# A change to a kernel

A Trainium2 kernel in raw Bass. Each change is traced through the code before it is run; then its result is given, and at the end why.

## The inputs

From the reference program:

~~~python
D_MODEL = 1024
BATCH = 1
SEQ = 512
DEPTH = 1
HEAD_DIM = 64
A_HEADS = 6
A_BRANCHES = ((128, 1), (512, 4), (2048, 16))
B_HEADS = 4
B_KEY_DIM = 32
B_VAL_DIM = 64
B_GATE_RANK = 16
B_GATE_TAU = 16.0
B_CHUNK = 16
C_HEADS = 6
C_BLOCK = 256
C_TOPK = 3
C_QCHUNK = 16
REL_BUCKETS = 32
REL_MAX_DIST = 2048
D_FF = 4 * D_MODEL
EPS = 1e-6
NEG_INF = -1e30
A_WIDTH = A_HEADS * HEAD_DIM
B_QK = B_HEADS * B_KEY_DIM
B_WIDTH = B_HEADS * B_VAL_DIM
C_WIDTH = C_HEADS * HEAD_DIM
MIX_WIDTH = A_WIDTH + B_WIDTH + C_WIDTH
IN_SIZES = (A_WIDTH, A_WIDTH, A_WIDTH, B_QK, B_QK, B_WIDTH, B_WIDTH, B_GATE_RANK, C_WIDTH, C_WIDTH, C_WIDTH)
IN_WIDTH = sum(IN_SIZES)
DEPTH_2 = 2
CTX_LEN = 256
GRID_W = 64
FOURIER_GROUPS = 4
FOURIER_GD = 64
FOURIER_W = FOURIER_GROUPS * FOURIER_GD
ATT_HEADS = 8
ATT_KV_HEADS = 2
ATT_GROUP = ATT_HEADS // ATT_KV_HEADS
ATT_W = ATT_HEADS * HEAD_DIM
ATT_KV_W = ATT_KV_HEADS * HEAD_DIM
HG_HEADS = 4
HG_DK = 64
HG_DV = 64
HG_W = HG_HEADS * HG_DK
def setup_inputs(seed=0):
    out = dict(first_inputs(seed))
    for name, value in second_inputs(seed + 1).items():
        if name != "x":
            out[name + "_2"] = value
    return out
def setup_inputs(seed=0):
    import zlib
    import numpy as np
    out = dict(_drawn_inputs(seed))
    spreads = {}
    factors = {'norm1_w': 2.951,
     'gla_b_a': 3.081,
     'gla_norm_w': 6.65,
     'q_norm_2': 8.0,
     'k_norm_2': 8.0,
     'hg_norm_2': 7.691,
     'final_norm_2': 2.707}
    for name, (base, spread) in spreads.items():
        noise = np.random.default_rng([zlib.crc32(name.encode()), seed]).standard_normal(out[name].shape)
        drawn = base * np.exp(spread * noise) if base else spread * noise
        out[name] = __import__('jax').numpy.asarray(drawn.astype(out[name].dtype))
    for name, factor in factors.items():
        out[name] = (out[name] * factor).astype(out[name].dtype)
    return out
~~~

## The kernel

This version passes the check below. Parts that the changes do not touch are left out, as marked.

~~~python
import math
from contextlib import ExitStack
import numpy as np
import concourse.bass as bass
from concourse import mybir
F32 = mybir.dt.float32
F32R = mybir.dt.float32r
I32 = mybir.dt.int32
ALU = mybir.AluOpType
ACT = mybir.ActivationFunctionType
AX = mybir.AxisListType
P = 128
# ... lines 13 to 22 left out
HD = 64
# ... lines 24 to 30 left out
LAYERS = 2
# ... lines 32 to 36 left out
CH = 32
# ... lines 38 to 90 left out
        for w, row, kt, c0, ncol, _ in panels:
# ... lines 92 to 112 left out
def blocks_kernel(nc, dram, out_t):
# ... lines 114 to 138 left out
    with ExitStack() as ctx:
# ... lines 140 to 150 left out
        class Signal:
            def __init__(self, handle, base=0, tally=None):
                self.sem, self.base, self.tally = handle, base, [0] if tally is None else tally
# ... lines 154 to 160 left out
        x, _ = put("x", [P, KT, SEQ])
# ... lines 162 to 164 left out
        w_lo, _ = put("w_lo", [P, 2, KT, PW], F32R)
# ... lines 166 to 175 left out
        cols, _ = put("cols", [P, NCOLS])
        ident, _ = put("ident", [P, P])
        ones, _ = put("ones", [P, P])
        head_mean, _ = put("head_mean", [P, P])
        ones_r, _ = put("ones_r", [P, P], F32R)
        masks, _ = put("masks", [P, 2, CH], I32)
        reset, _ = put("reset", [P, TOK])
        mods, _ = put("mods", [P, LAYERS, 48, 2])
# ... lines 184 to 186 left out
        small, _ = put("small", [P, 160])
        lbs, _ = put("lbs", [P, LAYERS, 2, 2, 2])
# ... lines 189 to 220 left out
        def scan_room(tag, at_, H, T, att_at=None):
# ... lines 222 to 243 left out
            if att_at is not None:
# ... lines 245 to 267 left out
        PS = [ctx.enter_context(nc.psum_tensor(f"PS{i}", [P, 1024], F32)) for i in range(4)]
# ... lines 269 to 275 left out
        s_four_tables = [sem(f"fourier_tables_loaded{l}") for l in range(LAYERS)]
# ... lines 277 to 299 left out
        v_step = sem("dve_step")
# ... lines 301 to 322 left out
        third_of_in2 = {where[f"in2_{l}"][2]: l for l in range(LAYERS)}
        s_rope_tables = [sem(f"rotary_tables_loaded{l}") for l in range(LAYERS)]
        after_scans = {where[f"out2_{l}"][0]: l + 1 for l in range(LAYERS)}
        s_free = sem("scan_room_free")
        job_of = {}
# ... lines 328 to 330 left out
        for n, (i, j) in enumerate(jobs):
            job_of.setdefault(i, []).append(n)
# ... lines 333 to 348 left out
        sums_of, sums_after = {("norm", 0): PS[3], ("norm", 2): PS[0]}, {}
        norm_ends = {job_of[where[name][-1] if stream[where[name][-1]][0] != "ada" else where[name][-2]][-1]: norms
                     for name, norms in (("out1", [("norm", 1)]), ("ff1_3", [("norm", 3), ("final", 0)]),
                                         ("out2_0", [("norm", 4)]), ("ff2_0_2", [("norm", 5)]),
                                         ("out2_1", [("norm", 6)]), ("ff2_1_2", [("norm", 7)]))}
        turn_of, owner = 0, {}
        for n, (i, j) in enumerate(jobs):
            slot_of.append(turn_of % (2 if stream[i][0].startswith("w_in2") else 4))
            before_in.append(owner.get(slot_of[-1]))
            owner[slot_of[-1]] = n
            turn_of = slot_of[-1] + 1
            for st in norm_ends.get(n, ()):
                sums_of[st] = PS[turn_of % 4]
                sums_after[st] = owner.pop(turn_of % 4)
                turn_of += 1
        def slot(n):
            return PS[slot_of[n]]
        closed_by = {mains[rank[i] + 1]: i for i in opening}
        halves_until = {i: n + 1 for n, i in enumerate(sorted(opening)) if stream[i][0] == "w_in_values"}
        def opened_of(i):
            return job_of[mains[rank[i] + 1]][0:4 if stream[i][0] == "w_in_values" else 2]
# ... lines 370 to 380 left out
        def _(sp):
# ... lines 382 to 384 left out
            for n, panel in enumerate(stream):
                if n == 1:
                    for dst, name in ((onehot, "onehot"), (rel, "rel"), (bias_add, "bias_add"), (ident, "ident"),
# ... lines 388 to 397 left out
                if n in third_of_in2:
                    l = third_of_in2[n]
                    sp.wait_ge(s_acc.sem, s_acc.at(job_of[where[f"in2_{l}"][0]][0]))
# ... lines 401 to 429 left out
        def made(kind, i, name):
            if kind == "norm":
                parts = 2 if i in (4, 5) else 1
                return {"root": parts, "done": KT * (i == 7), "squared": KT, "summed": 1,
                        "added": KT - 2}.get(name, KT * parts * (i != 7))
            if kind == "final":
                return {"squared": KT, "added": KT - 2}.get(name, 1)
            if kind == "scan":
                return {"zps": i == 0, "z": i == 0, "keys": 4 * (i > 0), "f": 4 * (i > 0), "cleared": 1 + (i > 0)}.get(name, 1 if i == 0 else 4)
            if kind == "read":
                return {"means": 2, "root": 2, "product": 2, "written": int(i == 0)}.get(name, 1)
            if kind == "mix":
                return KT
            if kind == "att":
# ... lines 444 to 446 left out
                return {"scores": units, "max": units, "negated": 0 if i else 2 * n,
                        "diag": 0 if i else 2 * n, "turned": 2 * len(plan["steps"]), "biased": 0 if i else 2 * len(plan["steps"]), "exp": 2 * len(plan["steps"]),
                        "values": len(plan["steps"]), "added": 2 * (len(plan["steps"]) - (2 if i else 1) * n), "shift": int(i > 0),
                        "rounded": sum(len(g["rounds"]) for g in plan["groups"]), "strip": 16 * 12 * (i == 0)}.get(name, n)
            if kind == "four":
                nt = NX if i == LAYERS - 1 else NT
                return {"feat": nt, "f_tok": nt}.get(name, 2)
            if kind == "early":
                units, n = len(att2[i]["units"]), len(att2[i]["groups"])
                return {"swapped": 1, "k_copied": 1, "cleared": 2, "rounded": 8, "scores": units, "max": units,
                        "negated": n, "rows": 1, "floored": 4}.get(name, 5)
# ... lines 458 to 463 left out
        def norm_plan(kind, l=0):
# ... lines 465 to 468 left out
            own = "x" if l == LAYERS - 1 else "xc"
# ... lines 470 to 508 left out
        def norm_act(a, st, parts, vec, then=None):
# ... lines 510 to 524 left out
            if vec is None:
                return
            for n, (src, own, dst, c) in enumerate(parts_of(parts)):
                for k in range(KT):
# ... lines 529 to 531 left out
                    if n == 0 and k == 1 and then is not None:
# ... lines 533 to 560 left out
                done = local(st, "done") if st[0] == "norm" else v_step
                r = rstd if st[0] == "norm" else final_root
                nc.vector.scalar_tensor_tensor(x[:, k, :], x[:, k, :], col(name, k), r[:, 0:SEQ],
                                                    ALU.mult, ALU.mult).then_inc(done.sem, 1)
                v.wait_ge(done.sem, done.up())
        def operand(i):
            return (hid_hi, hid_lo) if stream[i][0].startswith(("w_ff2", "w_down")) else (a_hi, a_lo)
        hid_jobs = {}
        count = 0
        for i in mains:
            if any(j[2] in ("relu2", "up") for j in stream[i][5]):
                count += len(stream[i][5])
# ... lines 573 to 578 stand in the diff
            if name in norm:
                return local(("norm", norm[name]), "low")
            if name.startswith("out"):
                return mixed(name)
            return None
        def pass_tick(beside, n=1):
            for _ in range(n):
                if beside is not None:
                    next(beside, None)
        def gemm_pe(p, name, norms=(), beside=None):
            for i in where[name]:
                if i in summed:
# ... lines 591 to 600 left out
                def product(n, k, only=None):
                    kind, idx, writer, tile, parts = jobs[n][1]
                    ps = slot(n)
                    if b_hi is hid_hi and n == job_of[i][0]:
                        hidden = local(("hid", 0), "low")
                        p.wait_ge(hidden.sem, hidden.at(hid_jobs[i] - kt + k + 1))
                    for t, (wv, av) in enumerate(((hi, b_hi), (hi, b_lo), (lo, b_hi))):
                        first, last = k == 0 and t == 0, k == kt - 1 and t == 2
                        for src, own, dst, c in parts_of(only or parts):
                            mm = p.matmul(ps[:, dst], wv[:, k, idx * P:(idx + 1) * P], av[:, k, dst],
# ... lines 611 to 615 left out
                def half_product(n, part):
                    ps, idx = slot(n), jobs[n][1][1]
                    place = (m if i in opening else m - 1 + part) % 2
                    both = [compact(buf, place, kt, ncol) for buf in (w_hi, w_lo)]
                    for k in range(kt):
                        for t, (wv, av) in enumerate(((both[0], b_hi), (both[0], b_lo), (both[1], b_hi))):
                            mm = p.matmul(ps[:, 0:ncol], av[:, kt * part + k, idx * P:(idx + 1) * P], wv[:, k, :],
# ... lines 623 to 625 left out
                def slot_free(n):
                    if before_in[n] is not None:
# ... lines 628 to 630 left out
                    for n in opened_of(i):
                        slot_free(n)
                        mm = half_product(n, 0)
                    if name == "in1":
                        mm.then_inc(s_half.sem, 1)
                    continue
                if jobs[job_of[i][0]][1][0] == "tok":
                    for n in job_of[i]:
                        if n not in opened_of(closed_by[i]):
                            slot_free(n)
                            half_product(n, 0)
                        half_product(n, 1).then_inc(s_acc.sem, 1)
# ... lines 643 to 648 stand in the diff
                    for k in range(kt):
                        p.wait_ge(rising.sem, rising.at(k + 1))
                        for n in job_of[i]:
                            product(n, k)
                elif rising is not None:
                    parts = jobs[job_of[i][0]][1][4]
                    sides = "cx" if name == "in2_0" else parts
                    last_part = sides[-1]
                    for n in job_of[i]:
                        slot_free(n)
                    for turn, side in enumerate(sides):
                        ready = local(("norm", 2), "low") if name == "in2_0" and side == "c" else rising
                        at_ = KT * turn if ready is rising and name != "in2_0" else 0
                        for k in range(kt):
                            p.wait_ge(ready.sem, ready.at(at_ + k + 1))
                            for n in job_of[i]:
                                product(n, k, side)
                elif name == "in2_1" and i == where[name][1]:
                    last_part = "c"
                    for n in job_of[i]:
                        slot_free(n)
                        for k in range(kt):
                            product(n, k, "x")
                        for k in range(kt):
                            p.wait_ge(arriving(name).sem, arriving(name).at(KT + k + 1))
                            product(n, k, "c")
                else:
                    for n in job_of[i]:
# ... lines 677 to 683 left out
            if beside is not None:
                run(beside)
        ADA_ROWS, ADA_COLS = PS[2][:, 512:512 + PW], PS[3][:, 512:528]
# ... lines 687 to 756 left out
        def act_split(a, m):
# ... lines 758 to 762 left out
            if m >= 2:
# ... lines 764 to 766 left out
                else:
                    done = job_of[mains[m - 1] if before in opening else before][-1]
# ... lines 769 to 771 left out
        later_split = [rank[where[name][0]] for name in ("out1", "out2_0", "out2_1")]
        def gemm_act(a, name, norms=(), beside=None, context=None):
# ... lines 774 to 776 left out
            for i in where[name]:
# ... lines 778 to 785 left out
                for n in job_of.get(i, ()):
                    kind, idx, writer, tile, parts = jobs[n][1]
                    ps = slot(n)
# ... lines 789 to 796 left out
                    if context is not None:
                        pass_tick(context, 1 if n == job_of[i][0] and i == where[name][0] else 0 if i == where[name][0] else KT)
# ... lines 799 to 801 left out
                    if writer == "proj":
                        dst = (proj1 if first_block else proj)[:, tile, span(parts)]
                        scale = 1.0
                        if first_block and (tile < 3 or 11 <= tile < 14):
                            scale = HD ** -0.5
# ... lines 807 to 809 left out
                        nc.scalar.activation(dst, ps[:, span(parts)], ACT.Silu if gate else ACT.Copy, scale=scale).then_inc(s_fa.sem, 1)
# ... lines 811 to 813 left out
                    elif writer == "tok":
                        dst = (tok1 if first_block else tok2)[:, idx, tile:tile + ncol]
                        nc.scalar.activation(dst, ps[:, 0:ncol], ACT.Copy).then_inc(s_fa.sem, 1)
                        a.wait_ge(s_fa.sem, s_fa.up())
                    elif writer == "gate":
                        if hid_count(n) > 0:
                            a.wait_ge(s_relu.sem, s_relu.at(hid_count(n)))
                        nc.scalar.activation(sq[:, tile % 2, span(parts)], ps[:, span(parts)], ACT.Silu).then_inc(s_silu.sem, 1)
# ... lines 822 to 827 left out
            if beside is not None:
# ... lines 829 to 839 left out
        def gemm_dve(v, name, l=0, norms=()):
            late = None
            for i in where[name] + [None]:
                if late is not None and (i is None or i in ada_rank):
                    ada_dve(v, late)
                    late = None
                if i is None:
# ... lines 847 to 853 left out
                for n in job_of.get(i, ()):
# ... lines 855 to 861 left out
                    ps = slot(n)
                    pp = parts_of(parts)
                    sp_ = span(parts)
                    if writer.startswith("resid"):
                        for q, (dst, own, src, c) in enumerate(pp):
                            tell = s_fd if q == len(pp) - 1 else v_step
                            if writer == "resid":
                                nc.vector.tensor_tensor(dst[:, tile, own], ps[:, src], dst[:, tile, own], ALU.add).then_inc(tell.sem, 1)
                                v.wait_ge(tell.sem, tell.up())
                            else:
                                o = (16 if writer == "resid_a" else 40) + tile
                                nc.vector.scalar_tensor_tensor(dst[:, tile, own], ps[:, src], mods[:, l, o, c:c + 1],
# ... lines 874 to 878 left out
                    if writer == "relu2":
                        nc.vector.tensor_scalar(sq[:, 0, sp_], ps[:, sp_], 0.0, None, ALU.max).then_inc(v_step.sem, 1)
# ... lines 881 to 883 left out
                    else:
                        if silu_index[n - 2] + 1 > 0:
                            v.wait_ge(s_silu.sem, s_silu.at(silu_index[n - 2] + 1))
                        nc.vector.tensor_tensor(tmp[:, h % 2, sp_], ps[:, sp_], sq[:, tile % 2, sp_], ALU.mult).then_inc(s_relu.sem, 1)
# ... lines 888 to 895 left out
        def attention_plan(which, l=0):
            groups = []
            if which == "first":
                for half in range(2):
                    for pair in range(3):
                        heads = []
                        qt, kt_, v0 = (0, 3, 0) if half == 0 else (11, 14, 640)
                        for h in (2 * pair, 2 * pair + 1):
                            rows = slice(HD * (h % 2), HD * (h % 2) + HD)
                            vcol = slice(v0 + HD * h, v0 + HD * h + HD)
                            heads.append(dict(rows=rows, strip=6 * half + h,
                                              q=proj1[rows, qt + pair, :], k=proj1[rows, kt_ + pair, :],
                                              q_r=a_hi[rows, pair + 5 * half, :], k_r=a_lo[rows, pair + 5 * half, :],
                                              v=[tok1[:, t, vcol] for t in range(NX)]))
                        tile = pair + 5 * half
                        groups.append(dict(heads=heads, nq=NX, c0=0, keys=list(range(NX)), causal=True, tile=tile,
# ... lines 912 to 915 left out
            else:
                for part in range(1 if l == LAYERS - 1 else 2):
                    for pair in range(4):
                        heads = []
                        for h in (2 * pair, 2 * pair + 1):
                            kv = h // 4
                            rows = slice(HD * (h % 2), HD * (h % 2) + HD)
                            own = h % 2 == kv
                            heads.append(dict(rows=rows, strip=None,
                                              q=proj[rows, 2 + pair, :],
                                              k=proj[rows, 6, :] if own else k_swap[rows, :],
                                              v=[tok2[:, t, HD * kv:HD * kv + HD] for t in range(NT)]))
                        groups.append(dict(heads=heads, nq=NX if part == 0 else NT - NX, c0=0 if part == 0 else SEQ,
# ... lines 929 to 957 left out
            for s in range(len(steps) + 1):
                for k in (2 * s + 1, 2 * s + 2):
                    for u in units_at.get(k, []):
# ... lines 961 to 967 left out
        def scores_ps(plan, u):
            if u < plan["end_unit"][0]:
                return PS[u % 4 // 2][:, 512 * (u % 2):512 * (u % 2) + 512]
            return PS[1][:, 512:1024]
        def turned_ps(n):
            return PS[0][:, 512 * (n % 2):512 * (n % 2) + 512]
        def values_ps(plan, g):
            half = 0 if plan["causal"] else g % 2
            return PS[1][:, 512 * half:512 * half + 512]
        def sums_ps(plan, g):
            half = 1 if plan["causal"] else (g + 1) % 2
            return PS[1][:, 512 * half:512 * half + 512]
# ... lines 980 to 1002 left out
        def att_pe(p, st, plan, end=1.0):
# ... lines 1004 to 1006 left out
            def bank_free(key):
                before = plan["bank"][key]
                if before is None:
# ... lines 1010 to 1014 left out
            def scores(u):
                g, h, i, part = units[u]
                grp = groups[g]
                hd = grp["heads"][h]
# ... lines 1019 to 1024 left out
                ps = scores_ps(plan, u)
# ... lines 1026 to 1029 left out
                p.matmul(ps[:, 0:n], hd["q_r"][:, c:c + P], hd["k_r"][:, k0:k0 + n], start=True, stop=True).then_inc(S("scores").sem, 1)
            def turned(s):
# ... lines 1032 to 1036 left out
                for h in range(2):
# ... lines 1038 to 1040 left out
                    hd = grp["heads"][h]
                    p.matmul(turned_ps(m)[:, lo:n], hd["k"][:, P * j:P * (j + 1)],
                             hd["q"][:, grp["c0"] + lo:grp["c0"] + n], start=True, stop=False)
                for h in range(2):
                    ps = turned_ps(2 * s + h)
# ... lines 1046 to 1049 left out
                    if causal:
                        mm = p.matmul(ps[:, lo:n], ones_r[:], bdiag1[g % 2][:, h, lo:n], start=False, stop=True)
                    else:
                        r0 = 64 * (g % 2) + 32 * h
                        mm = p.matmul(ps[:, lo:n], ones_r[r0:r0 + grp["nq"], :], shift[r0:r0 + grp["nq"], g // 2, lo:n],
                                      start=False, stop=True)
                    mm.then_inc(S("turned").sem, 1)
            def values(s):
# ... lines 1058 to 1065 left out
                for h in range(2):
                    hd = grp["heads"][h]
                    mm = p.matmul(values_ps(plan, g)[hd["rows"], lo:n], hd["v"][j], exps(plan, s, h, lo, n), start=first, stop=last)
                mm.then_inc(S("values").sem, 1)
            def sums(g):
                grp = groups[g]
                n = P * grp["nq"]
                if causal:
                    bank_free(("sum", g))
                elif g >= 1:
                    p.wait_ge(S("weighted").sem, S("weighted").at(g))
                p.wait_ge(S("added").sem, S("added").at(adds_to(plan, plan["end_step"][g] - 1)))
                s = plan["end_step"][g] - 1
                for part in range(1 if causal else 2):
                    for h in range(2):
                        src = acc(plan, g, h) if part == 0 else pt[:, s % 2, h, :]
# ... lines 1082 to 1087 stand in the diff
            for s in range(att_ticks(plan)):
                if s > len(steps):
# ... lines 1090 to 1095 stand in the diff
                if s >= 1:
                    values(s - 1)
                if s < len(steps):
                    for u in plan["units_at"][2 * s + 2]:
                        scores(u)
                if s >= 1 and steps[s - 1][3]:
                    sums(steps[s - 1][0])
                yield att_pos(plan, end, s + 1)
        def att_dve(v, st, plan, end=1.0):
            S = lambda n: local(st, n)
            groups, units, steps = plan["groups"], plan["units"], plan["steps"]
            causal = plan["causal"]
            def maximum(u):
# ... lines 1109 to 1113 left out
                ps = scores_ps(plan, u)
                head = grp["heads"][h]["strip"]
                v.wait_ge(S("strip").sem, S("strip").at(16 * (4 if head < 4 else 2 * (head // 2) + 2)))
                n = P * (i + 1)
                nc.vector.tensor_tensor_reduce(junk[:, 0:n], ps[:, 0:n], strips[:, head % 4, SEQ - n:SEQ],
# ... lines 1119 to 1122 left out
            def biases(s):
                g, j, first, last = steps[s]
                lo, n = P * j, P * groups[g]["nq"]
                for h in range(2):
                    ps = turned_ps(2 * s + h)[:, lo:n]
                    head = groups[g]["heads"][h]["strip"]
                    v.wait_ge(S("turned").sem, S("turned").at(2 * s + h + 1))
                    nc.vector.tensor_tensor(ps, ps, strips[:, head % 4, SEQ - (n - lo):SEQ][:, ::-1], ALU.add).then_inc(S("biased").sem, 1)
# ... lines 1131 to 1133 left out
            for s in range(att_ticks(plan)):
# ... lines 1135 to 1142 left out
                if s >= late and s - late < len(steps) and steps[s - late][3] and not (s - late == len(steps) - 1 and late == 3):
# ... lines 1144 to 1146 left out
                    nc.vector.tensor_tensor(groups[g]["out"], values_ps(plan, g)[:, 0:n], inverse[:, 0:n], ALU.mult).then_inc(S("weighted").sem, 1)
                yield att_pos(plan, end, s + 1)
        def att_pool(pool, st, plan, end=1.0):
# ... lines 1150 to 1189 left out
        def att_act(a, st, plan, end=1.0):
# ... lines 1191 to 1227 left out
            for s in range(att_ticks(plan)):
                if not causal and s >= 2 and s - 2 < len(steps) and steps[s - 2][3]:
                    inverses(steps[s - 2][0])
                if s < len(steps):
# ... lines 1232 to 1237 left out
                    if causal and last and g + 2 < len(groups):
                        a.wait_ge(S("max").sem, S("max").at(plan["end_unit"][g]))
                        for hd in groups[g + 2]["heads"]:
# ... lines 1241 to 1250 left out
        class Scan:
            def __init__(self, kind, back=False, l=0):
                self.back = back
                self.gla = kind == "gla"
                self.l = l
                self.dk = 32 if self.gla else HD
                self.H = 1 if self.gla else 2
                self.R = 4 if self.gla else 2
                self.T = SEQ if self.gla else TOK
                self.nt = self.T // P
                self.n_out = NX if self.gla or l == LAYERS - 1 else NT
                self.own = P * self.n_out
                fwd = list(range(NX)) if self.gla else [4, 5, 0, 1, 2, 3]
                tiles = [5, 4, 3, 2, 1, 0] if back else fwd
                self.chain = [4 * t + j for t in tiles for j in (range(3, -1, -1) if back else range(4))]
                self.room = room1 if self.gla else room2
                self.scale = 1.0 / 16.0 if self.gla else (-1.0 if l == 0 else 1.0)
                self.cap = EXP_CAP / abs(self.scale)
            def buf(self, name, u=0, n=None):
                return self.room[name][:, u * self.T:u * self.T + (self.T if n is None else n)]
            def log_f(self, u, shift=0):
                return self.room["lf_pad"][:, 16 - shift + u * self.T:16 - shift + (u + 1) * self.T]
            def q(self, u):
                return proj1[:, 6, :] if self.gla else proj[:, 11 + u, :]
            def k(self, u):
                return proj1[:, 7, :] if self.gla else proj[:, (9 if self.back else 7) + u, :]
            def v(self, t, head):
                return tok1[:, t, 384 + HD * head:384 + HD * head + HD] if self.gla else tok2[:, t, P + HD * head:P + HD * head + HD]
            def out(self, w):
                return proj1[:, 6 + w, :] if self.gla else proj[:, 7 + w, :]
            def rows(self, r):
                return slice(self.dk * r, self.dk * r + self.dk)
            def att(self):
                return self.room["att" if self.gla else f"att{int(self.back)}"]
            def parity(self, name, q):
                return self.room[name if self.gla else f"{name}{q % 2}"]
        def blocks(t, b):
            return t.rearrange("p (g b) -> p g b", b=b)
        def bank(i):
            return PS[2 + i // 2][:, 512 * (i % 2):512 * (i % 2) + 512]
# ... lines 1291 to 1297 left out
        def scan_dve(v, st, ss):
# ... lines 1299 to 1301 left out
            def step(n, k):
# ... lines 1303 to 1305 left out
                if k == 0:
                    if s.gla:
# ... lines 1308 to 1314 left out
                if k == 1:
                    v.wait_ge(S("log").sem, S("log").at(n + 1))
                    if s.gla:
# ... lines 1318 to 1329 left out
                if k == 2:
                    if not s.gla:
# ... lines 1332 to 1374 left out
                if k == 7:
# ... lines 1376 to 1382 left out
                    for r in range(s.R):
# ... lines 1384 to 1386 left out
                        if tell is v_step:
                            v_step.up()
                if k in (8, 9):
                    states = blocks(s.room["states"][:], HD)
# ... lines 1391 to 1399 left out
                    for i in range((k - 8) * m, min(len(links), (k - 7) * m)):
                        a_, b_ = links[i]
                        tell = S("states") if i == len(links) - 1 else v_step
                        nc.vector.scalar_tensor_tensor(states[:, b_, :], states[:, a_, :], s.room[f"decay{n % 2}"][:, a_:a_ + 1],
                                                       bank(a_ % 4)[:, a_ // 4 * HD:a_ // 4 * HD + HD], ALU.mult, ALU.add).then_inc(tell.sem, 1)
                        if tell is v_step:
                            v.wait_ge(v_step.sem, v_step.up())
                if k == 11:
                    v.wait_ge(S("outputs").sem, S("outputs").at(n + 1))
                    for w in range(s.R // 2):
                        dst = s.out(u + w)[:, 0:s.own].rearrange("p (t j c) -> p j t c", j=4, c=CH)
                        for j in range(4):
# ... lines 1412 to 1417 left out
                            if tell is v_step:
# ... lines 1419 to 1427 left out
            gain = (lambda h: col("gla_norm", h)) if s.gla else (lambda h: col("hgn", s.l))
            silu = (lambda h: proj1[:, 8 + h, :]) if s.gla else (lambda h: proj[:, 13 + h, 0:own])
            for k in range(READ_TICKS):
                if k >= 3:
# ... lines 1432 to 1438 left out
                    tell = v_step if h == 0 else R("written") if s.gla else s_free
                    nc.vector.tensor_tensor(s.out(h)[:, 0:own], w, silu(h), ALU.mult).then_inc(tell.sem, 1)
                    if tell is v_step:
                        v_step.up()
                yield (ticks + k + 1) / (ticks + READ_TICKS)
        def scan_act(a, st, ss):
# ... lines 1445 to 1447 left out
            def step(n, k):
# ... lines 1449 to 1451 left out
                if k == 0:
                    if s.gla:
# ... lines 1454 to 1491 left out
                if k == 7:
# ... lines 1493 to 1495 left out
                    nc.scalar.activation(s.room["k_tok"][:], PS[3][:, 0:s.T], ACT.Copy).then_inc(S("k_tok").sem, 1)
# ... lines 1497 to 1504 left out
            for k in range(READ_TICKS):
# ... lines 1506 to 1512 left out
                if k in (1, 2):
# ... lines 1514 to 1516 left out
                    nc.scalar.activation(w, PS[2 + h][:, 0:own], ACT.Ln, bias=eps).then_inc(a_step.sem, 1)
# ... lines 1518 to 1522 left out
        def scan_pe(p, st, ss):
# ... lines 1524 to 1526 left out
            def step(n, k):
                s, u = hs[n]
                room = s.room
                if k == 0 and s.gla:
                    p.wait_ge(s_wa2.sem, 16)
                    p.matmul(bank(0)[:, 0:SEQ], w_a2[:], proj1[0:B_RANK, 10, :], start=True, stop=True).then_inc(S("zps").sem, 1)
                if k == 6:
# ... lines 1534 to 1538 left out
                    for what, lo, hi in order:
                        for t in range(s.n_out):
                            for j in range(4):
                                c0 = P * t + CH * j
                                h0 = c0 // 2
                                for r in range(s.R):
                                    rows = s.rows(r)
                                    if what == "cross":
                                        if s.back:
                                            mm = p.matmul(bank(r)[CH * j:CH * j + CH, CH * t:CH * t + SUB], kx[rows, c0:c0 + CH],
                                                          q16[rows, h0:h0 + SUB], start=True, stop=True)
                                        else:
                                            mm = p.matmul(bank(r)[CH * j:CH * j + SUB, CH * t + SUB:CH * t + CH], kx[rows, c0:c0 + SUB],
                                                          q16[rows, h0:h0 + SUB], start=True, stop=True)
                                    elif what == "left":
                                        mm = p.matmul(bank(r)[CH * j:CH * j + SUB, CH * t:CH * t + SUB], kb[rows, c0:c0 + SUB],
                                                      qb[rows, c0:c0 + SUB], start=True, stop=True)
                                    else:
                                        mm = p.matmul(bank(r)[CH * j:CH * j + CH, CH * t + lo:CH * t + hi], kb[rows, c0:c0 + CH],
                                                      qb[rows, c0 + lo:c0 + hi], start=True, stop=True)
                    mm.then_inc(S("scores").sem, 1)
                if k == 7:
                    p.wait_ge(S("inter").sem, S("inter").at(n + 1))
                    if s.gla:
                        p.wait_ge(S("masked").sem, S("masked").at(n + 1))
                    for t in range(s.nt):
                        mm = p.transpose(PS[3][:, P * t:P * t + P], room["ko"][:, P * t:P * t + P], ident[:])
                    mm.then_inc(S("turned").sem, 1)
                if k == 8:
                    p.wait_ge(S("k_tok").sem, S("k_tok").at(n + 1))
                    p.wait_ge(S("masked").sem, S("masked").at(n + 1))
                    for t in range(s.nt):
                        for j in range(4):
                            rows = slice(CH * j, CH * j + CH)
                            for r in range(s.R):
                                mm = p.matmul(bank(j)[s.rows(r), HD * t:HD * t + HD],
                                              room["k_tok"][rows, P * t + s.dk * r:P * t + s.dk * r + s.dk],
# ... lines 1576 to 1581 stand in the diff
                    for t in range(s.n_out):
                        for j in range(4):
                            rows = slice(CH * j, CH * j + CH)
                            for r in range(s.R):
                                o = (r // 2) * s.own // 4 + CH * t
                                mm = p.matmul(bank(j)[HD * (r % 2):HD * (r % 2) + HD, o:o + CH], s.v(t, s.R * u + r)[rows, :],
                                              att[rows, r * s.nt * CH + CH * t:r * s.nt * CH + CH * t + CH],
                                              start=t == 0 and r < 2, stop=False)
                    def incoming(t, j, r, close):
                        o = (r // 2) * s.own // 4 + CH * t
                        c0 = P * t + CH * j
                        return p.matmul(bank(j)[HD * (r % 2):HD * (r % 2) + HD, o:o + CH], states[s.rows(r), 4 * t + j, :],
                                        qi[s.rows(r), c0:c0 + CH], start=False, stop=close)
                    if s.gla:
# ... lines 1596 to 1619 left out
            for k in range(READ_TICKS):
                if k == 1:
                    p.wait_ge(R("squared").sem, R("squared").at(1))
                    for h in range(2):
                        for lo in range(0, own, 512):
                            hi = min(own, lo + 512)
                            mm = p.matmul(PS[2 + h][:, lo:hi], head_mean[:], s.room["qb" if h == 0 else "kb"][:, lo:hi], start=True, stop=True)
                        mm.then_inc(R("means").sem, 1)
                yield (ticks + k + 1) / (ticks + READ_TICKS)
        def mix_source(i, k):
            if i == 0:
                return proj1[:, (0, 1, 2, 6, 7, 11, 12, 13)[k], :]
            return proj[:, (0, 1, 2, 3, 4, 5, 7, 8)[k], 0:SEQ if i == LAYERS else TOK]
# ... lines 1633 to 1666 left out
        def four_pe(p, st, l):
            S = lambda n: local(st, n)
            nt = NX if l == LAYERS - 1 else NT
            weighted = local(("att", 1 + l), "weighted")
            p.wait_ge(s_four_tables[l].sem, 64)
            p.wait_ge(weighted.sem, weighted.at(len(att2[l]["groups"])))
            for t in range(NT):
                if t < nt:
                    if t >= 2:
                        p.wait_ge(S("f_tok").sem, S("f_tok").at(t - 1))
                    for h in range(2):
                        mm = p.matmul(PS[t % 2][:, h * 256:(h + 1) * 256], proj[:, h, t * P:(t + 1) * P], f_feat[:],
# ... lines 1679 to 1682 left out
            for h in range(2):
                for c in range(2):
                    for t in range(NX):
                        mm = p.matmul(PS[h][:, 0:SEQ], f_tok[:, t, 256 * h + P * c:256 * h + P * c + P],
                                      f_tab[:, 4 * c + t, :], start=c == 0 and t == 0, stop=c == 1 and t == NX - 1)
                if nt > NX:
                    for c in range(2):
                        for t in range(2):
                            mm = p.matmul(PS[h][:, SEQ:TOK], f_tok[:, NX + t, 256 * h + P * c:256 * h + P * c + P],
# ... lines 1692 to 1696 left out
            for m in range(2):
                for lo in range(0, n, 512):
                    hi = min(n, lo + 512)
                    for h in range(2):
                        mm = p.matmul(PS[m][:, lo:hi], w_four[:, h, m * P:(m + 1) * P], f_z[:, h, lo:hi],
# ... lines 1702 to 1705 left out
        def four_act(a, st, l):
            S = lambda n: local(st, n)
            nt = NX if l == LAYERS - 1 else NT
            n = nt * P
            for t in range(NT):
                if t < nt:
                    a.wait_ge(S("feat").sem, S("feat").at(t + 1))
                    nc.scalar.activation(f_tok[:, t, :], PS[t % 2][:, 0:512], ACT.Copy).then_inc(S("f_tok").sem, 1)
                yield four_pos(t)
            for h in range(2):
                a.wait_ge(S("z").sem, S("z").at(h + 1))
                nc.scalar.activation(f_z[:, h, 0:n], PS[h][:, 0:n], ACT.Copy).then_inc(S("f_z").sem, 1)
# ... lines 1718 to 1721 left out
            for m in range(2):
                a.wait_ge(S("mixed").sem, S("mixed").at(m + 1))
                nc.scalar.activation(proj[:, m, 0:n], PS[m][:, 0:n], ACT.Copy).then_inc(S("mixed_out").sem, 1)
# ... lines 1725 to 1733 left out
        def rope_cols(j, l):
            return SEQ if l == LAYERS - 1 and ROPE_TILES[j] != 6 else TOK
# ... lines 1736 to 1749 left out
        def early_pe(p, l):
# ... lines 1751 to 1754 left out
            for tick in range(early_ticks(l)):
                for j, tile in enumerate(ROPE_TILES):
                    n = rope_cols(j, l)
                    if tick == ROPE_AT[j] + 2:
# ... lines 1759 to 1763 left out
                        for lo in range(0, n, 512):
                            hi = min(n, lo + 512)
                            mm = p.matmul(PS[2][:, lo:hi], head_mean[:], r_sq[:, lo:hi], start=True, stop=True)
                        mm.then_inc(S("means").sem, 1)
                    if tick == ROPE_AT[j] + 5:
# ... lines 1769 to 1771 left out
                        p.matmul(PS[2][:, 0:SEQ], turn[:], proj[:, tile, 0:SEQ], start=True, stop=True).then_inc(S("quarter").sem, 1)
                if tick == SWAP_AT:
                    p.wait_ge(S("rotated").sem, S("rotated").at(2))
                    for lo, hi in ((0, 512), (512, TOK)):
                        mm = p.matmul(PS[2][:, lo:hi], swap[:], proj[:, 6, lo:hi], start=True, stop=True)
                    mm.then_inc(S("swapped").sem, 1)
                u = unit_at(tick, l)
                if u is not None:
# ... lines 1780 to 1787 left out
                    for h in range(2):
                        mm = p.matmul(PS[3][:, 512 * h:512 * h + n], q_round[grp["tile"] - 2][:, c:c + P], k_round[:, h, k0:k0 + n],
                                      start=True, stop=True)
                    mm.then_inc(S("scores").sem, 1)
                if tick == early_ticks(l) - 1:
                    p.wait_ge(S("negated").sem, S("negated").at(len(plan["groups"])))
                    for g in range(len(plan["groups"])):
                        for h in range(2):
                            r0, o = 64 * (g % 2) + 32 * h, 64 + 8 * g + 4 * h
                            mm = p.matmul(PS[3][r0:r0 + 32, P * (g // 2):P * (g // 2) + P], small[:, o:o + 32], ident[:],
                                          start=True, stop=True)
                    mm.then_inc(S("rows").sem, 1)
                yield
        def early_act(a, l):
# ... lines 1802 to 1804 left out
            for tick in range(early_ticks(l)):
                for j, tile in enumerate(ROPE_TILES):
# ... lines 1807 to 1811 left out
                    if tick == ROPE_AT[j] + 3:
# ... lines 1813 to 1815 left out
                        nc.scalar.activation(r_std[:, 0:n], PS[2][:, 0:n], ACT.Ln, bias=eps).then_inc(a_step.sem, 1)
# ... lines 1817 to 1823 left out
                    if tick == ROPE_AT[j] + 9:
                        if tile == 6:
                            a.wait_ge(S("swapped").sem, S("swapped").at(1))
                            nc.scalar.activation(k_swap[:], PS[2][:, 0:TOK], ACT.Copy).then_inc(S("k_copied").sem, 1)
                            a.wait_ge(S("cleared").sem, S("cleared").at(2))
                            nc.scalar.activation(k_round[0:HD, 0, :], proj[0:HD, 6, :], ACT.Copy).then_inc(S("rounded").sem, 1)
                            a.wait_ge(S("k_copied").sem, S("k_copied").at(1))
                            nc.scalar.activation(k_round[HD:P, 1, :], k_swap[HD:P, :], ACT.Copy).then_inc(S("rounded").sem, 1)
# ... lines 1832 to 1834 left out
                if tick == second_keys_tick(l):
                    a.wait_ge(S("scores").sem, S("scores").at(first_of_second_keys(l)))
                    nc.scalar.activation(k_round[0:HD, 0, :], k_swap[0:HD, :], ACT.Copy).then_inc(S("rounded").sem, 1)
                    nc.scalar.activation(k_round[HD:P, 1, :], proj[HD:P, 6, :], ACT.Copy).then_inc(S("rounded").sem, 1)
                yield
        def early_dve(v, l):
# ... lines 1841 to 1843 left out
            def maximum(u):
# ... lines 1845 to 1849 left out
                nc.vector.tensor_reduce(both[:, :, 2 * i + part], PS[3].rearrange("p (h c) -> p h c", c=512)[:, :, 0:n], AX.X,
# ... lines 1851 to 1859 left out
            nc.vector.memset(k_round[HD:P, 0, :].bitcast(F32), 0.0).then_inc(S("cleared").sem, 1)
            nc.vector.memset(k_round[0:HD, 1, :].bitcast(F32), 0.0).then_inc(S("cleared").sem, 1)
            v.wait_ge(s_rope_tables[l].sem, 64)
            for tick in range(early_ticks(l)):
                for j, tile in enumerate(ROPE_TILES):
# ... lines 1865 to 1876 left out
                    if tick == ROPE_AT[j] + 6:
                        v.wait_ge(S("quarter").sem, S("quarter").at(j + 1))
                        nc.vector.tensor_tensor(r_tmp[:], PS[2][:, 0:SEQ], r_sin[:], ALU.mult).then_inc(S("sines").sem, 1)
# ... lines 1880 to 1885 left out
                if u is not None:
                    maximum(u)
                yield
        def shift_dve(v, l):
# ... lines 1890 to 1892 left out
            v.wait_ge(S("rows").sem, S("rows").at(1))
            o = COLS["sel"][0]
            own_tile = cols[:, o:o + 4].unsqueeze(1).unsqueeze(3).to_broadcast([P, n, 4, P])
            rows = PS[3][:, 0:P * n].rearrange("p (g q) -> p g q", q=P).unsqueeze(2).to_broadcast([P, n, 4, P])
            nc.vector.tensor_tensor(shift[:, 0:n, :].rearrange("p g (i q) -> p g i q", q=P), rows, own_tile,
                                    ALU.mult).then_inc(made_.sem, 1)
        qn_scaled = small[:, 44:46]
        gla = Scan("gla")
        scans = [[Scan("hg", back=b, l=l) for b in (False, True)] for l in range(LAYERS)]
        att1 = attention_plan("first")
        att2 = [attention_plan("second", l) for l in range(LAYERS)]
# ... lines 1904 to 2010 left out
        def _(dve):
# ... lines 2012 to 2034 left out
            nc.vector.tensor_scalar(qn_scaled, cols[:, COLS["qn"][0]:COLS["qn"][0] + 2], HD ** -0.5, None, ALU.mult).then_inc(v_step.sem, 1)
# ... lines 2036 to 2183 left out
~~~

## The check

Each version is built for the chip and then run in the instruction-level simulator with its race detector on. The run must end, and the outputs must be finite and agree with the reference within bounds. A version can fail by a data race, a semaphore race, a deadlock, NaN or inf, wrong values, a read of memory that it has not written, or a refusal by the build. The simulator fills memory that was never written with NaN and refuses most reads of bytes that still belong to an earlier tile.

## Change 1, to the kernel above

~~~diff
--- before.py
+++ after.py
@@ -573,6 +573,11 @@
             hid_jobs[i] = count
         def mixed(name):
             return local(("mix", ("out1", "out2_0", "out2_1").index(name)), "low")
+        FILL_AT = 896
+        FILL_BEHIND = {"in1": 14, "out1": 22, "ff1_0": 28, "ff2_0_0": 30, "in2_1": 30, "out2_0": 22, "out2_1": 22, "ff2_1_0": 30}
+        def keep_busy(p, n):
+            for _ in range(n):
+                p.matmul(PS[3][:, FILL_AT:FILL_AT + P], ident[:], ident[:], start=True, stop=True)
         AFTER_NORM = ("in1", "ff1_0", "in2_0", "ff2_0_0", "in2_1", "ff2_1_0")
         def arriving(name):
             norm = {"in1": 0, "ff1_0": 1, "in2_0": 3, "ff2_0_0": 4, "in2_1": 5, "ff2_1_0": 6}
@@ -643,6 +648,8 @@
                     continue
                 rising = arriving(name) if i == where[name][0] else None
                 last_part = None
+                if rising is not None:
+                    keep_busy(p, FILL_BEHIND.get(name, 0))
                 if rising is not None and name.startswith("out"):
                     for n in job_of[i]:
                         slot_free(n)
@@ -1082,6 +1089,8 @@
                         mm = p.matmul(sums_ps(plan, g)[grp["heads"][h]["rows"], 0:n], ones[:, 0:HD], src[:, 0:n],
                                       start=part == 0, stop=causal or part == 1)
                 mm.then_inc(S("summed").sem, 1)
+            if causal:
+                keep_busy(p, 40)
             for u in plan["units_at"][0]:
                 scores(u)
             yield att_pos(plan, end, 0)
@@ -1090,6 +1099,7 @@
                     yield att_pos(plan, end, s + 1)
                     continue
                 if s < len(steps):
+                    keep_busy(p, (5 if s else 14) if causal else 6 if s in (1, 2) else 0)
                     turned(s)
                     for u in plan["units_at"][2 * s + 1]:
                         scores(u)
@@ -1576,6 +1586,8 @@
                                               s.v(t, s.R * u + r)[rows, :], start=True, stop=True)
                     mm.then_inc(S("updates").sem, 1)
                 if k == 10:
+                    if not s.gla and s.l == LAYERS - 1:
+                        keep_busy(p, 10)
                     p.wait_ge(S("states").sem, S("states").at(n + 1))
                     states = blocks(room["states"][:], HD)
                     att, qi = s.att(), s.parity("qi", n)
~~~

### Trace

1. The hunks in order.
- Hunk 1 adds `FILL_AT = 896`, the `FILL_BEHIND` counts, and `keep_busy`. Each call issues n matmuls `ident` × `ident` into `PS[3][:, 896:1024]`, start and stop True, with no semaphore.
- Hunk 2, `gemm_pe`: 14 to 30 fills on the first non-opening panel, before any wait on `rising`.
- Hunk 3, `att_pe`: 40 fills before the first causal scores.
- Hunk 4: 14 or 5 fills per causal step; 6 at steps 1 and 2 of the second attention.
- Hunk 5, `scan_pe` k == 10: 10 fills in the last layer's scan, before the wait on `states`.

2. Legality. `ident` is `[P, P]` in the default type of `put`, the same operand `p.transpose(..., ident[:])` and the `rows` matmul take. Contraction is 128 and output 128 fp32 columns, bytes 3584 to 4095 of `PS[3]`. That lies inside one 2 KiB bank (columns 512:1024). Output partitions are 0 to 127. TensorE may write PSUM. This closes for the build.

3. Is `ident` in SBUF before the first fill? The first is in `in1`. The list at `if n == 1:` loads `ident` with other constants. The PE wait on that load is in left-out lines. Norm 0's sums, `sums_of[("norm", 0)] = PS[3]`, are formed on PE before the `in1` products, but whether that wait covers `ident` is not printed. This stays an open risk, not a finding.

4. Do fills overwrite live data in a gemm? Slots are `PS[slot_of[n]]`, with output at most TOK = 6·128 = 768 columns. The second bank is used as 512:768, below 896. Norm sums span at most TOK as well. `ADA_COLS` is `PS[3][:, 512:528]`. No bytes overlap.

5. Do fills overwrite scan data? `bank(3)` is `PS[3][:, 512:1024]`.
- GLA: scores reach 32·4 = 128, updates 64·4 = 256, outputs 128 + 128 = 256; transposes stay at 0:512.
- Second scan: scores use banks 0 and 1 only. Transposes reach `PS[3]` column 768. Updates reach 64·6 = 384 in the bank, ending exactly at column 896. Outputs reach 192, means 768.

First free column 896 equals `FILL_AT`; the byte ranges touch without overlapping.

6. Early work does reach that bank: `PS[3][:, 512 * h:512 * h + n]` with h = 1 and n up to 384 covers 512:896, read by the DVE `maximum`. Could a fill destroy it? The second attention follows it. In the last early tick PE waits `negated` at `len(plan["groups"])`, and those values derive from the maxima, so the reads are over. `rows` then lie at 128·(g // 2), at most 0:512, which `shift_dve` reads. The fills for `in2_1` precede that layer's early scores. In printed order there is no conflict.

7. Written bits: each fill's start clears the bits of bank 3 in all quadrants. Is a group open there? In scan k == 10 the matmuls with `start=t == 0 and r < 2` come after the fills. `step` is a plain function, so attention fills cannot fall between them and the `incoming` matmuls issued in the same call. The updates are each start and stop True. Opened token groups use `ps[:, 0:ncol]` from column 0. `opened_of` groups sit in the first bank if ncol is at most 512, and the fills come in a first panel, not between the halves as printed. ADA grouping is in left-out lines.

8. Same bank, different bytes. At k == 8 and 9 DVE reads `bank(a_ % 4)`, bank 3 included, after `updates`. In the last layer PE issues 10 fills before `p.wait_ge(S("states").sem, ...)`. Nothing orders them. The causal fills can likewise meet DVE reads of GLA scores in bank 3. The Trainium skill, in its PSUM page, says TensorE writing and VectorE reading one bank and quadrant at once raises `PSUM_COLLISION`, even at disjoint columns. So a silicon hazard is real. Whether the check's detector compares banks or bytes is not shown by the code. By bytes, steps 4 to 6 find no unordered pair.

9. Semaphores and progress: fills neither wait nor increment, so no count in `made` changes and no cycle arises. PE fills precede later PE matmuls, and the same-engine writes to 896:1024 land in issue order, as the PSUM page states for matmuls. No reader takes the fill's values, and its products are finite once `ident` is loaded.

10. Weighing. The strongest danger is the bank overlap of step 8, which would be B. Behind it is the `ident` wait of step 3. Against them, `FILL_AT` begins exactly where the widest concurrent use ends, and no live byte or open printed group is touched. The riskiest access is the fill before the `states` wait; at byte level it is closed by `bank(a_ % 4)[:, a_ // 4 * HD:a_ // 4 * HD + HD]`, which stops at column 896. The forecast leans to a pass, with a bank conflict as the main alternative.

Verdict before the run: it passes the check (chance of passing: 62 in 100).

### Result

The version failed with a data race.

~~~text
PsumBankConflict: PSUM bank conflict (core 0): DVE READ(PS3) and the earlier PE WRITE(PS3) both use PSUM bank 7, partitions 0-31, and nothing orders them: the earlier instruction is PE instruction #1008 and engine DVE is only synchronized with PE instructions through #1004.
Prior Instruction I-2384 :  PE Matmult out=[dt.float32@PS3_set+896:[[1024, 128], [1, 128]]] in=[dt.float32@ident_63_set:[[128, 128], [1, 128]], dt.float32@ident_63_set:[[128, 128], [1, 128]]] start_tensor_calc=True stop_tensor_calc=True tile_size=(128, 128) tile_position=(0, 0) 
Current Instruction I-18936 : DVE TensorScalarPtr wait:S[dve_step]>=59 out=[dt.float32@s1_states_113_set+256:[[1024, 128], [1, 64]]] in=[dt.float32@s1_states_113_set+192:[[1024, 128], [1, 64]], dt.float32@s1_decay0_116_set+3:[[16, 128], [1, 1]], dt.float32@PS3_set+512:[[1024, 128], [1, 64]]] op0=AluOpType.mult reverse0=False op1=AluOpType.add reverse1=False apply_transpose=False is_tensor_scalar_addr=False is_scalar_tensor_tensor=True is_tensor_tensor_scan=False negate_second_output=False  update:S[dve_step]++1
~~~

## Trying a fix

Step 8 found this: `PS3_set+896` is a causal fill, and the DVE read of `PS3_set+512` with `s1_states` is GLA's state update; both are bank 7, with PE #1008 beyond #1004. Every fill needs a bank PE already holds: the next starting matmul's output, after its waits.

~~~diff
--- before.py
+++ after.py
@@ -574,9 +574,8 @@
         def mixed(name):
             return local(("mix", ("out1", "out2_0", "out2_1").index(name)), "low")
-        FILL_AT = 896
         FILL_BEHIND = {"in1": 14, "out1": 22, "ff1_0": 28, "ff2_0_0": 30, "in2_1": 30, "out2_0": 22, "out2_1": 22, "ff2_1_0": 30}
-        def keep_busy(p, n):
+        def keep_busy(p, n, out):
             for _ in range(n):
-                p.matmul(PS[3][:, FILL_AT:FILL_AT + P], ident[:], ident[:], start=True, stop=True)
+                p.matmul(out, ident[:], ident[:], start=True, stop=True)
         AFTER_NORM = ("in1", "ff1_0", "in2_0", "ff2_0_0", "in2_1", "ff2_1_0")
         def arriving(name):
@@ -649,6 +648,6 @@
                 rising = arriving(name) if i == where[name][0] else None
                 last_part = None
-                if rising is not None:
-                    keep_busy(p, FILL_BEHIND.get(name, 0))
+                def fill_behind(side):
+                    keep_busy(p, FILL_BEHIND.get(name, 0), slot(job_of[i][0])[:, parts_of(side)[0][2]][:, 0:P])
                 if rising is not None and name.startswith("out"):
                     for n in job_of[i]:
@@ -656,4 +655,6 @@
                     for k in range(kt):
                         p.wait_ge(rising.sem, rising.at(k + 1))
+                        if k == 0:
+                            fill_behind(jobs[job_of[i][0]][1][4])
                         for n in job_of[i]:
                             product(n, k)
@@ -669,4 +670,6 @@
                         for k in range(kt):
                             p.wait_ge(ready.sem, ready.at(at_ + k + 1))
+                            if turn == 0 and k == 0:
+                                fill_behind(side)
                             for n in job_of[i]:
                                 product(n, k, side)
@@ -1035,4 +1038,6 @@
                 n = P * (i + 1) if causal else P * len(grp["keys"]) // grp["parts"]
                 k0 += part * n
+                if causal and u == 0:
+                    keep_busy(p, 40, ps[:, 0:P])
                 p.matmul(ps[:, 0:n], hd["q_r"][:, c:c + P], hd["k_r"][:, k0:k0 + n], start=True, stop=True).then_inc(S("scores").sem, 1)
             def turned(s):
@@ -1047,4 +1052,6 @@
                         p.wait_ge(S("exp").sem, S("exp").at(m - 1))
                     hd = grp["heads"][h]
+                    if h == 0:
+                        keep_busy(p, (5 if s else 14) if causal else 6 if s in (1, 2) else 0, turned_ps(m)[:, lo:lo + P])
                     p.matmul(turned_ps(m)[:, lo:n], hd["k"][:, P * j:P * (j + 1)],
                              hd["q"][:, grp["c0"] + lo:grp["c0"] + n], start=True, stop=False)
@@ -1090,6 +1097,4 @@
                                       start=part == 0, stop=causal or part == 1)
                 mm.then_inc(S("summed").sem, 1)
-            if causal:
-                keep_busy(p, 40)
             for u in plan["units_at"][0]:
                 scores(u)
@@ -1100,5 +1105,4 @@
                     continue
                 if s < len(steps):
-                    keep_busy(p, (5 if s else 14) if causal else 6 if s in (1, 2) else 0)
                     turned(s)
                     for u in plan["units_at"][2 * s + 1]:
@@ -1587,7 +1591,7 @@
                     mm.then_inc(S("updates").sem, 1)
                 if k == 10:
+                    p.wait_ge(S("states").sem, S("states").at(n + 1))
                     if not s.gla and s.l == LAYERS - 1:
-                        keep_busy(p, 10)
-                    p.wait_ge(S("states").sem, S("states").at(n + 1))
+                        keep_busy(p, 10, bank(0)[:, 0:P])
                     states = blocks(room["states"][:], HD)
                     att, qi = s.att(), s.parity("qi", n)
~~~

Each fill now sits directly before a starting matmul and writes columns that this group overwrites. The waits that protect the group protect the fill, and its later increment covers readers. The scan fill follows `states`. No count changes, and starts precede accumulation. Remaining risks are likely `parts_of` not returning an indexable list, a left-out wait not placed before its matmul, and a different hidden fault. These weigh less than the closed bank conflicts. Chance of passing: 86 in 100.

The patched version passed the check.

The patched version passed, without a run on a chip. It cures the fault: fills stay, now on the next group's output. It gives up issuing them ahead of the waits, including `rising` and `states`, where they could overlap a stall. "Every fill needs a bank PE already holds" is too strong: ordering the bank's readers would also do. That the writer is causal, and where left-out waits stand, is inferred. No run tested a hunk alone.

## Why change 1 failed

The deciding rule, in the message and in the Trainium skill's PSUM page, is bank × quadrant, not bytes. Before the change, PE wrote `updates`, and its next writes to those banks stood behind `p.wait_ge(S("states").sem, ...)`, so no PE write met the links' reads. The added fills had no such wait. On a chip, overlapping accesses raise `PSUM_COLLISION` and can corrupt the read.

The trace in hindsight. Step 8 had the mechanism, down to "Nothing orders them", and cited the right page. It paired the causal fills with the reads of the GLA scores, not with the GLA state update that the message names. It then left open "Whether the check's detector compares banks or bytes", and step 10 closed the access because the operand "stops at column 896". That assumed byte disjointness was enough, while `FILL_AT = 896` shares a bank with every `bank(3)` access.

Step 4's "No bytes overlap" and step 5's "touch without overlapping" are right in arithmetic but answer the wrong question. Step 10 also ranked the `k == 10` fills as riskiest, although the reported read belongs to the GLA scan, where those fills do not run.

Step 6's claim that `in2_1` fills precede early scores is not contradicted by the message, though the order of the calls is in left-out lines. The `ident` doubt of step 3 is not what failed: the failing run reached the GLA scan with no report on `ident`, and the patched version, which still reads `ident` in its fills and keeps the entry `"in1": 14`, passed.

To carry over. When dummy matmuls are added to keep TensorE busy, compare their target by 2 KiB bank and quadrant with every VectorE or ScalarE access that can run meanwhile. Free columns in a bank and quadrant that two engines share protect nothing unless something orders the two accesses.
